# Two-layer conditioned trunk of gated recurrent mixers, layer norms and convolutional FFNs

A Trainium2 kernel in Tile, and a series of changes to it. Each change is traced through the code, then its result is given.

The kernel runs a two-layer trunk whose large products use split operands (`wh`, `wl` and high and low activations) and, in `strassen` and `proj_gen`, Winograd-style block products accumulated in PSUM. PE multiplies and transposes, ACT evacuates and splits, DVE and Pool combine and normalize, and DMAs stream weights and spill rows to DRAM tiles. Background work sits in Python lists: each `bg_step` first runs due work from `pend` and then starts one unit of `bg`, while `row_step` does the same for `rowq`. `strassen` produces the FFN blocks with two `bg_step` calls per `wino`, and `proj_gen` then runs seven products of `nj` blocks each, with one `bg_step` per block. Semaphores come from tracked tile accesses, so what the code must respect is the number of slots per tag and the order in which tiles of one tag are first written.

## The inputs

The reference program's inputs, by name, type and shape:

~~~text
x: float32 [1, 1024, 1024]
c: float32 [1, 1024]
cond_w: float32 [1024, 1024]
cond_b: float32 [1024]
ada_w: float32 [2, 1024, 6144]
ada_b: float32 [2, 6144]
ln_g: float32 [2, 2, 1024]
ln_b: float32 [2, 2, 1024]
ffn_up: float32 [2, 1024, 5632]
ffn_conv_w: float32 [2, 3, 2816]
ffn_conv_b: float32 [2, 2816]
ffn_down: float32 [2, 2816, 1024]
gdn_w_in: float32 [1024, 4112]
gdn_conv_w: float32 [4, 3072]
gdn_a_log: float32 [8]
gdn_dt_bias: float32 [8]
gdn_norm_w: float32 [128]
gdn_w_out: float32 [1024, 1024]
ret_w_in: float32 [1024, 6144]
ret_w_out: float32 [2048, 1024]
gmlp_w_in: float32 [1024, 4096]
gmlp_ln_g: float32 [2048]
gmlp_ln_b: float32 [2048]
gmlp_w_s: float32 [8, 128, 128]
gmlp_b_s: float32 [8, 128]
gmlp_w_out: float32 [2048, 1024]
sb_w_in: float32 [1024, 3072]
sb_w_out: float32 [1024, 1024]
~~~

## The kernel

This version passes the check below. Parts that the changes do not touch are left out, as marked.

~~~python
import math
from contextlib import ExitStack, nullcontext
import numpy as np
import concourse.bass as bass
from concourse import mybir
from concourse._compat import with_exitstack
F32 = mybir.dt.float32
F32R = mybir.dt.float32r
AF = mybir.ActivationFunctionType
ALU = mybir.AluOpType
AX = mybir.AxisListType
P = 128
D = 1024
S = 1024
KT = D // P
HALF = 512
NCH = S // P
GH = 8
RH = 4
F = 2816
NF = F // P
HP = 3000
ABLK = ("11", "12", "22", "S1", "S2", "S3", "S4")
ALPHA = 4.0 ** 0.25
BAL = {"r11": 0, "r12": 0, "r22": 0, "rS1": 0, "rS2": 0, "rS3": 0, "rS4": 0, "rw21": 0, "rwT1": 0, "rwT2": 0, "rwT3": 0, "rwT4": 0, "rn": 0, "rh": 1, "011": 0, "012": 0, "022": 0, "0S1": 0, "0S2": 0, "0S3": 0, "0S4": 0, "0w21": 0, "0wT1": 0, "0wT2": 0, "0wT3": 0, "0wT4": 0, "0n": 1, "0h": 0, "f11": 0, "f12": 0, "f22": 0, "fS1": 0, "fS2": 0, "fS3": 0, "fS4": 0, "fw21": 0, "fwT1": 0, "fwT2": 0, "fwT3": 0, "fwT4": 0, "fn": 1, "fh": 0, "gw": 99, "gh": 0, "gn": 3, "b1": 0, "b2": 0, "b3": 0, "b4": 0, "bT": 0, "ba": 0, "rw11": 0, "rw22": 0, "0w11": 0, "0w22": 0, "fw11": 0, "fw22": 0}
LN_EPS = 1e-5
@with_exitstack
def trunk_kernel(ctx: ExitStack, tc, A):
    nc = tc.nc
    pe, act, dve, pool, sp = nc.tensor, nc.scalar, nc.vector, nc.gpsimd, nc.sync
    cp = ctx.enter_context(tc.tile_pool(name="cp", bufs=1))
    sb = ctx.enter_context(tc.tile_pool(name="sb", bufs=1))
    ps = ctx.enter_context(tc.tile_pool(name="ps", bufs=4, space=bass.MemoryType.PSUM))
    dr = ctx.enter_context(tc.tile_pool(name="dr", bufs=1, space=bass.MemoryType.DRAM))
    BUFS = {"hTa": 8, "hTb": 8, "qkv": 20, "aux": 4, "auh": 8, "lane": 4, "cv": 4, "ada": 1,
            "wr": 2, "wh": 2, "wl": 2, "t2": 3, "sm": 14, "sm2": 6, "st": 8, "s8": 6, "S": 4, "qx": 3, "fs": 1, "xT": 2}
    def tl(tag, shape, dt=F32, name=None):
        return sb.tile(shape, dt, tag=tag, name=name or tag, bufs=BUFS[tag])
    def two(tag, dt=F32, name=None):
        if tag in ("qkv", "auh"):
            return tl(tag, [P, HALF], dt, name), tl(tag, [P, HALF], dt, name)
        t = tl(tag, [P, 2, HALF], dt, name)
        return t[:, 0], t[:, 1]
    def ct(name, shape, dt=F32):
        return cp.tile(shape, dt, tag=name, name=name)
    def acc_tile():
        return ps.tile([P, HALF], F32, tag="acc", name="acc", bufs=4)
    def mm_tile():
        return ps.tile([P, HALF], F32, tag="mm", name="mm", bufs=2)
    def sc_tile():
        return ps.tile([P, HALF], F32, tag="sc", name="sc", bufs=2)
    def acc4():
        return [acc_tile(), acc_tile(), acc_tile(), acc_tile()]
    def bc(ap, n):
        return ap.unsqueeze(2).to_broadcast([ap.shape[0], ap.shape[1], n])
    def bm(ap, n):
        return ap.unsqueeze(1).to_broadcast([ap.shape[0], n, ap.shape[1]])
    def v4(ap):
        return ap.rearrange("p (c f) -> p c f", f=P)
    def flat(ap):
        return ap.rearrange("p a b -> p (a b)")
    def hs(half):
        return slice(half * HALF, (half + 1) * HALF)
    xs = [dr.tile([S, D], F32, tag=f"xs{i}", name=f"xs{i}") for i in range(3)]
    oTd = [dr.tile([GH, P, S], F32, tag="oTd0", name="oTd0")]
    def split(dst_h, dst_l, src, eng=dve):
        act.activation(dst_h, src, AF.Copy)
        eng.tensor_tensor(dst_l, src, dst_h, ALU.subtract)
    anchor = {}
    def after(key):
        return tc.issue_after(anchor[key].ins) if key in anchor else nullcontext()
    def kn(ap):
        return ap.rearrange("p (k n) -> p k n", n=P)
    def load_w(src, tags=("wh", "wl"), raw="wr", eng=dve):
        wr = tl(raw, [P, D])
        anchor["w"] = sp.dma_start(wr, src)
        wh = tl(tags[0], [P, D], F32R, name="wh")
        wl = tl(tags[1], [P, D], F32R, name="wl")
        split(wh, wl, wr, eng)
        return kn(wh), kn(wl)
    def mm3(acc, w, k, hl, first, last, mm=pe.matmul):
        wh, wl = w
        mm(acc, wl[:, k], hl[0], start=first, stop=False)
        mm(acc, wh[:, k], hl[1], start=False, stop=False)
        mm(acc, wh[:, k], hl[0], start=False, stop=last)
    bg, pend = [], []
    bg_ps = [None]
    bg_tag = ["wr"]
    def bg_step(tile=mm_tile):
        bg_ps[0] = tile
        for p in pend:
            p[0] -= 1
        while pend and (pend[0][0] <= 0 or not bg):
            pend.pop(0)[1]()
            if not bg:
                break
        if bg:
            nxt = bg.pop(0)()
            if nxt:
                pend.append(list(nxt))
    rowq, rowp = [], []
    def row_step():
        if rowp:
            rowp.pop()()
        if rowq:
            nxt = rowq.pop(0)()
            if nxt:
                rowp.append(nxt[1])
    def gemm_feat(src, hT_, step=True):
        w = load_w(src)
        accs = [acc_tile() for _ in hT_]
        for a, ht in zip(accs, hT_):
            for k in range(KT):
                mm3(a, w, k, ht[k], k == 0, k == KT - 1)
        if step:
            bg_step(acc_tile)
        return accs
    cT = ct("cT", [P, KT])
    sp.dma_start(cT, A["cT"])
    dtb = ct("dtb", [P, GH])
    sp.dma_start(dtb, A["gdn_dt_bias"].to_broadcast([P, GH]))
    nea = ct("nea", [P, GH])
    sp.dma_start(nea, A["gdn_a_log"].to_broadcast([P, GH]))
    act.activation(nea, nea, AF.Exp)
    dve.tensor_scalar(nea, nea, -1.0, None, ALU.mult)
# ... lines 126 to 131 left out
    def col_sum(a, tile=None):
        pt = (tile or mm_tile)()
        for j in range(4 * len(a)):
            pe.matmul(pt[:, j:j + 1], a[j // 4][:, j % 4 * P:j % 4 * P + P], ones[:, 0:1], start=True, stop=True)
        return pt
    def by_cols(banks, w, v, k):
        for j, bank in enumerate(banks):
            pe.matmul(bank[:, 0:1], w[:, j * P:(j + 1) * P], v[:, k:k + 1], start=(k == 0), stop=(k == KT - 1))
# ... lines 140 to 155 left out
    def vcol(name):
        a, n = VC[name]
        return vc[:, a:a + n]
# ... lines 159 to 167 left out
    def bias_cols(i, j):
        return ada_b[:, i * 48 + j * 8:i * 48 + j * 8 + 8]
    def row_load(src, key=None, eng=sp, tag="auh"):
        t = two(tag, F32, "rowb")
        with after(key):
            for hf in range(2):
                eng.dma_start(t[hf], src[:, hs(hf)].to_broadcast([P, HALF]))
        return t
    def bg_ada(i, j, kind):
        box = {}
        def unit(nh, kp):
            wr = tl(bg_tag[0], [P, 2, HALF], name="mvw")
            c0 = j * D + nh * HALF
            sp.dma_start(wr, A["ada_w"][i, kp * 256:(kp + 1) * 256, c0:c0 + HALF].rearrange("(a p) n -> p a n", p=P))
            return 2 if bg_tag[0] == "xT" else 1, lambda: work(nh, kp, wr)
        def work(nh, kp, wr):
            if kp == 0:
                box["a"] = tl("ada", [P, HALF])
            a = box["a"]
            for kk in range(2):
                k = kp * 2 + kk
                if k == 0:
                    dve.tensor_scalar(a, wr[:, 0], e[:, 0:1], None, ALU.mult)
                else:
                    dve.scalar_tensor_tensor(a, wr[:, kk], e[:, k:k + 1], a, ALU.mult, ALU.add)
            if kp < KT // 2 - 1:
                return
            if kind == "col":
                if nh == 0:
                    vecs[i, j] = ct(f"v{i}{j}", [P, KT])
                gs = slice(4 * nh, 4 * nh + 4)
                v, b = vecs[i, j][:, gs], bias_cols(i, j)[:, gs]
                tp, pt = bg_ps[0](), tl("sm2", [P, 4], name="cs")
                for g in range(4):
                    pe.transpose(tp[:, g * P:(g + 1) * P], a[:, g * P:(g + 1) * P], ident)
                for g in range(4):
                    act.activation(a[:, g * P:(g + 1) * P], tp[:, g * P:(g + 1) * P], AF.Copy, accum_out=pt[:, g:g + 1])
                if j in (1, 2, 4):
                    dve.scalar_tensor_tensor(v, pt, 1.0, b, ALU.add, ALU.add)
                else:
                    dve.tensor_add(v, pt, b)
            else:
                if nh == 0:
                    rows[i, j] = row_load(A["ada_b"][i:i + 1, j * D:(j + 1) * D], ("x", i))
                g = rows[i, j][nh]
                pt = bg_ps[0]()
                pe.matmul(pt, ones, a, start=True, stop=True)
                dve.scalar_tensor_tensor(g, pt, 1.0, g, ALU.add, ALU.add)
        for nh in range(2):
            for kp in range(KT // 2):
                bg.append(lambda nh=nh, kp=kp: unit(nh, kp))
    def fold(i, which, ln_idx):
        sh, sc = vecs[i, 3 * which], vecs[i, 1 + 3 * which]
        g = ln_gc[:, ln_idx * 8:ln_idx * 8 + 8]
        b = ln_bc[:, ln_idx * 8:ln_idx * 8 + 8]
        scale = ct(f"fs{i}{which}", [P, KT])
        shift = ct(f"fh{i}{which}", [P, KT])
        dve.tensor_mul(scale, sc, g)
        dve.tensor_mul(shift, sc, b)
        dve.tensor_add(shift, shift, sh)
        return scale, shift
    def build_one(tag, xts, scale, shift, f, eng=dve):
        pt = mm_tile()
        for t in range(4):
            pe.transpose(pt[:, t * P:(t + 1) * P], xts[t][:, f * P:(f + 1) * P], ident)
        tmp = tl("t2", [P, HALF])
        act.activation(tmp, pt, AF.Identity, bias=shift[:, f:f + 1], scale=scale[:, f:f + 1])
        ht = two(tag, F32R, "hT")
        split(ht[0], ht[1], tmp, eng)
        return ht
    def build_hT(tag, xts, scale, shift, fr=range(KT)):
        return [build_one(tag, xts, scale, shift, f) for f in fr]
    def load_row(src, half, t, key=None, tag="lane"):
        xt = tl(tag, [P, D], name="xt")
        r0 = half * HALF + t * P
        with after(key), after("w" if key is None else None):
            sp.dma_start(xt, src[r0:r0 + P, :])
        return xt
    def mma(acc, t, a, w, first, last, mm):
        sl = slice(t * P, (t + 1) * P)
        mm(acc, a[1][:, sl], w[0], start=first, stop=False)
        mm(acc, a[0][:, sl], w[1], start=False, stop=False)
        mm(acc, a[0][:, sl], w[0], start=False, stop=last)
    def normalize(xt, mv, on_act):
        if on_act:
            dve.scalar_tensor_tensor(mv[:, 2:3], mv[:, 0:1], -1.0, mv[:, 3:4], ALU.mult, ALU.mult)
            act.activation(xt, xt, AF.Identity, bias=mv[:, 2:3], scale=mv[:, 3:4])
        else:
            dve.tensor_scalar(xt, xt, mv[:, 0:1], mv[:, 3:4], ALU.subtract, ALU.mult)
    def proj_ln(half, nk, get_hl, wsrc, xsrc, G, key=None, final=None, hooks=(), per=2, tag="lane", done=None):
        hooks = list(hooks)
        xts = []
# ... lines 260 to 272 left out
        for nh in range(2):
# ... lines 274 to 294 left out
            for t in range(4):
# ... lines 296 to 302 left out
                if nh == 1:
# ... lines 304 to 310 left out
                    else:
                        (gB, bB), dst = final
                        r0 = half * HALF + t * P
                        for h2 in range(2):
                            dve.scalar_tensor_tensor(xt[:, hs(h2)], xt[:, hs(h2)], mv[:, 0:1], gB[h2],
                                                     ALU.subtract, ALU.mult)
                            dve.scalar_tensor_tensor(xt[:, hs(h2)], xt[:, hs(h2)], mv[:, 3:4], bB[h2],
                                                     ALU.mult, ALU.add)
                            sp.dma_start(dst[r0:r0 + P, hs(h2)], xt[:, hs(h2)])
        if done:
            for k in range(nk - 4, nk):
                done(k)
        while hooks:
            hooks.pop(0)()
        return xts
    def ln_store(half, t, xts, dst, key):
        r0 = half * HALF + t * P
        anchor[key] = act.dma_start(dst[r0:r0 + P, :], xts[t])
    def gain_rows(n, key, tag="auh"):
        return [row_load(A[nm][n:n + 1, :], key, sp, tag) for nm in ("ln_g", "ln_b")]
    xg = [dr.tile([S, D], F32, tag=f"xg{i}", name=f"xg{i}") for i in range(3)]
    def bg_gain(n, src, dst, tag="lane"):
        gb = []
        def unit(c, r):
            if r == 0:
                gb[:] = [tl("auh", [P, HALF], name="gb") for _ in range(2)]
                with after("wi") if tag == "xT" else nullcontext():
                    for t, nm in zip(gb, ("ln_g", "ln_b")):
                        sp.dma_start(t, A[nm][n:n + 1, hs(c)].to_broadcast([P, HALF]))
            x = tl(tag, [P, HALF], name="xg")
            rs = slice(r * P, r * P + P)
            with after("wi") if tag == "xT" else nullcontext():
                sp.dma_start(x, src[rs, hs(c)])
            if r == 7:
                return gain(x, rs, c)
            return 1, lambda: gain(x, rs, c)
        def gain(x, rs, c):
            pool.tensor_tensor(x, x, gb[0], ALU.mult)
            pool.tensor_tensor(x, x, gb[1], ALU.add)
            (sp if tag == "lane" else pool).dma_start(dst[rs, hs(c)], x)
        for c in range(2):
            for r in range(8):
                (bg if tag == "lane" else rowq).append(lambda c=c, r=r: unit(c, r))
    def ln_hooks(half, xts, tag, vecs2, out, dst, key, npool=0):
        def build(f):
            out.append(build_one(tag, xts, *vecs2(), f, pool if f < npool else dve))
        return ([lambda f=f: build(f) for f in range(KT)]
                + [lambda t=t: ln_store(half, t, xts, dst, key) for t in range(4)])
    def build_T(B, xts, scale, shift, tags):
        tags = dict(zip(("T1", "T2", "T3", "T4", "22"), tags))
        tags["12"] = tags["T1"]
        for nm in tags:
            B[nm] = [None] * 4
        def put(nm, k, src, eng=dve):
            t = two(tags[nm], F32R, nm)
            split(t[0], t[1], src, eng)
            B[nm][k] = t
        def load(f, tag):
            pt = mm_tile()
            for t in range(4):
                pe.transpose(pt[:, t * P:(t + 1) * P], xts[t][:, f * P:(f + 1) * P], ident)
            tmp = tl(tag, [P, HALF], name="bt")
            act.activation(tmp, pt, AF.Identity, bias=shift[:, f:f + 1], scale=scale[:, f:f + 1])
            return tmp
        raw = []
# ... lines 376 to 382 left out
        def whole(b, k):
            pt = mm_tile()
            for i, x in enumerate(B[b][k]):
                pe.matmul(pt, one, x, start=(i == 0), stop=(i == 1))
            return pt
        def rest():
            for k in range(4):
                t1, b22 = raw[k]
                x11 = whole("11", k)
                dve.tensor_sub(b22, b22, t1)
                put("T3", k, b22, pool if BAL["b3"] & 1 << k else dve)
                dve.tensor_add(b22, b22, x11)
                put("T2", k, b22, pool if BAL["bT"] & 1 << k else dve)
                dve.tensor_sub(t1, t1, x11)
                put("T1", k, t1, pool if BAL["b1"] & 1 << k else dve)
                dve.tensor_sub(b22, whole("21", k), b22)
                put("T4", k, b22)
# ... lines 400 to 443 left out
    def load_first(n):
        ti = first[n]
        src = A["gdn_wab"] if ti is None else A["gdn_wqkv"][ti]
        ws.append(load_w(src, ("wh", "wl") if n < 2 else ("aux", "aux"), "hTa"))
    def mod_loads(g):
        w = mw[g] = [tl("hTb" if g < 2 else "qkv", [P, HALF] if g > 1 else [P, 2, HALF], name="mvw") for _ in range(4 if g < 2 else 8)]
        for j, t in enumerate(w):
            sp.dma_start(t, A["ada0"][g][:, 2 * j:2 * j + 2] if g < 2 else A["ada0"][g][:, j])
# ... lines 452 to 475 left out
    def turn(half, f):
        pt = mm_tile()
        for t in range(4):
            pe.transpose(pt[:, t * P:(t + 1) * P], xt[half][t][f // 4][:, f % 4 * P:(f % 4 + 1) * P], ident)
        return pt
# ... lines 481 to 556 left out
    def c64(name, dt=F32):
        return ct(name, [P, NCH, GH], dt)
    U, DT, R, St = {}, {}, {}, {}
    cj, ir = {}, {}
    RTX = {}
# ... lines 562 to 564 left out
    def pq(inst, cost):
        if pin[0] is not None:
            tc.add_manual_dep(inst.ins, pin[0].name,
# ... lines 568 to 571 left out
    def pm(out, lhsT, rhs, start=True, stop=True, cost=0.216):
        pq(pe.matmul(out, lhsT, rhs, start=start, stop=stop), cost)
    def ptr(out, src):
        pq(pe.transpose(out, src, ident), 0.109)
    def after_ev(*names):
        return ("ev", names)
    def emit(name, lat=0.0):
        events[name] = clk[0] + lat
# ... lines 580 to 614 left out
    def fx(ti, n):
        return feats[ti][n // 4][:, n % 4 * P:(n % 4 + 1) * P]
    def q4s(q4):
        return slice(q4 * 4, (q4 + 1) * 4)
    free = {"qkv": 20 - 2 * (len(first) - 1), "lane": 4, "aux": 4, "auh": 8, "t2": 3}
    def take(tag, n):
        while free[tag] < n:
            yield lambda: free[tag] >= n
        free[tag] -= n
    def give(tag, n):
        free[tag] += n
# ... lines 626 to 656 left out
    Ld = dr.tile([GH, P, S], F32, tag="Ld", name="Ld")
# ... lines 658 to 671 left out
    def t_path(p):
# ... lines 673 to 675 left out
        X = tl("lane", [P, 32, 32], name="X")
# ... lines 677 to 715 left out
        Y = tl("lane", [P, 32, 32], name="Y")
        dve.transpose(flat(Y), flat(X))
        T = tl("lane", [P, 32, 32], name="T")
# ... lines 719 to 728 left out
        RX = tl("lane", [P, 32, 32], name="RX")
        dve.transpose(flat(RX), flat(T))
        TP = tl("lane", [P, 32, 32], name="TP")
        act.activation(TP, T.rearrange("p i j -> p j i"), AF.Copy)
        TX = tl("lane", [P, 32, 32], name="TX")
# ... lines 734 to 738 left out
    def rx(h, n):
        return R[h][n // 4][:, n % 4 * P:n % 4 * P + P]
    def dx_(h, n):
        return DT[h, n // 4][:, n % 4 * P:n % 4 * P + P]
    def t_chain(p):
        heads = pairs[p]
        yield after_ev(("T", p), ("Dt", p - 1))
        RX, TX = RTX[p]
# ... lines 747 to 868 left out
    def vrx(h, n):
        return fx(2 * GH + h, n)
# ... lines 871 to 949 left out
    zd = dr.tile([GH, P, S], F32, tag="zd", name="zd")
    def ssq_late(ti):
        yield LAT["ssq"]
        ssq_tile(ti, ptr)
        emit(("f", ti), 1.0)
    def filler(items):
        for kind, ti in items:
            if kind == "h":
# ... lines 958 to 992 left out
    LAT = {"kk": 3.05, "ld": 1.14, "g1": 17.30, "gm": 2.50, "mm": 1.81, "T": 4.98, "X": 3.38, "fs": 1.3, "T0": 5.00, "t1": 1.65, "t2": 2.35, "t3": 1.34, "D": 2.67, "s1": 1.60, "s2": 1.22, "s3": 1.26, "tail": 12.31, "ssq": 9.30, "fv": 2.85}
# ... lines 994 to 998 left out
    K, V = GH, 2 * GH
# ... lines 1000 to 1009 left out
    def gate_phase(units, mixer, n, tags, early=(), held={}):
        raws = []
        for k in range(n):
# ... lines 1013 to 1024 left out
            raw = held.get(k) or two(tags[k], F32, "raw")
            for hf in range(2):
                if k not in held:
                    anchor["x", mixer] = sp.dma_start(raw[hf], oTd[mixer][k][:, hs(hf)])
                dve.tensor_tensor(raw[hf], raw[hf], gs[hf], ALU.mult)
            raws.append(raw)
        return raws
    def out_hl(raws):
        done = {}
        def get(half, k):
            hl = done.pop((half, k), None)
            if hl is None:
                hl = two("hTb", F32R, "hl")
                split(hl[0], hl[1], raws[k][half])
                if len(raws) == GH:
                    done[half, k] = hl
            return hl
        return get
    def c_of(q, a, b):
        if b is None:
            return a
        dve.tensor_tensor(b, a, b, ALU.add)
        return b
    def strassen(hT0, xts, scale, shift, items, tags=("hTb", "hTb", "qkv", "qkv", "aux"), direct=False):
        B = {"11": hT0[:4], "21": hT0[4:]}
        nblk = [0]
        nacc = [0]
        def mm_on(*a, **kw):
            return pe.matmul(*a, skip_group_check=True, **kw)
        held = {}
        def side(n, s):
            out = []
            for u in items[n][:2]:
                w = held.pop(u.offset, None) or load_w(u)
                if n == 0 and s == 0:
                    held[u.offset] = w
                X = acc_tile()
                for i, b in enumerate((("11", "21"), ("12", "22"))[s]):
                    for k in range(4):
                        mm3(X, w, k + 4 * i, B[b][k], i == 0 and k == 0, i == 1 and k == 3)
                out.append(X)
            return out
        ahead, sinks = {}, {}
        for n in (1, 0):
            X = side(n, 0)
            if direct:
                sinks[n] = items[n][2]()
                for i in range(2):
                    sinks[n](2 * i, X[i], None)
                continue
            ahead[n] = [tl("cv", [P, 516], name="ah")[:, 0:HALF] for _ in range(2)]
            for t, x in zip(ahead[n], X):
                act.activation(t, x, AF.Copy)
        rest = build_T(B, xts, scale, shift, tags)
        def block(src):
            n = nblk[0]
            nblk[0] += 1
            t = tl(("wh", "wl")[n % 2], [P, 2, HALF], F32R, name="wb")
            split(t[:, 0], t[:, 1], src)
            return kn(t[:, 0]), kn(t[:, 1])
        def prod(src, b, onto=None):
            w = block(src)
            if onto is None:
                nacc[0] += 1
                acc = (acc_tile, acc_tile, sc_tile)[nacc[0] % 3]()
            else:
                acc = onto
            for k in range(4):
                mm3(acc, w, k, B[b][k], onto is None and k == 0, k == 3, mm_on if onto is not None else pe.matmul)
            return acc
        def psub(x, y, op=ALU.subtract):
            t = mm_tile()
            dve.tensor_tensor(t, x, y, op)
            return t
        def wino(n, sink):
            ua, ub = items[n][:2]
            wa, wb = tl("wr", [P, D]), tl("wr", [P, D])
            sp.dma_start(wa, ua)
            anchor["wi"] = sp.dma_start(wb, ub)
            a11, a12, a21, a22 = wa[:, hs(0)], wa[:, hs(1)], wb[:, hs(0)], wb[:, hs(1)]
            def copy_of(X, tag="cv"):
                t = tl(tag, [P, 516] if tag == "cv" else [P, HALF], name="pc")[:, 0:HALF]
                act.activation(t, X, AF.Copy)
                return t
            X = prod(a11, "11")
            p1 = copy_of(X)
            s1 = psub(a21, a22, ALU.add)
            sink(0, prod(a12, "21"), p1)
            s2 = psub(s1, a11)
            Z = prod(s1, "T1")
            z5 = copy_of(Z)
            s4 = psub(a12, s2)
            prod(s2, "T2", X)
            u2 = copy_of(X)
            s3 = psub(a11, a21)
            prod(s4, "22", Z)
            sink(1, Z, u2)
            bg_step()
            prod(s3, "T3", X)
            u3 = copy_of(X, "t2")
            sink(3, X, z5)
            sink(2, prod(a22, "T4"), u3)
            bg_step()
            if n > 4:
                row_step()
        bg_tag[0] = "lane"
        for n in range(2):
            if not direct:
                sinks[n] = items[n][2]()
                for i in range(2):
                    sinks[n](2 * i, ahead[n][i], None)
            X = side(n, 1)
            for i in range(2):
                sinks[n](2 * i + 1, X[i], None)
            if n == 0:
                rest()
            if items[n][3]:
                items[n][3]()
        for n in range(2, len(items)):
            wino(n, items[n][2]())
            if items[n][3]:
                items[n][3]()
        bg_tag[0] = "wr"
        return B
    def ablk_of(src, tag="cv"):
        def ablk(nm, j):
            raw = tl(tag, [P, 516 if tag == "cv" else HALF], name="ar")[:, 0:HALF]
            anchor["w"] = anchor["a"] = sp.dma_start(raw, src[j, ABLK.index(nm)])
            return raw
        return ablk
    def proj_gen(nj, ablk, wsrc, slots, xsrc, G, final, ln_next, tag, ltags, dst, key, mm=pe.matmul, gate=None):
        bal = {nm: BAL[ltags[4] + nm] for nm in ABLK + ("w11", "w21", "w22", "wT1", "wT2", "wT3", "wT4", "n", "h")}
        pa = [tl("aux", [P, 2, HALF], name="pa") for _ in range(4)]
        p1 = [pa[t // 2][:, t % 2] for t in range(4)]
        p5 = [pa[2 + t // 2][:, t % 2] for t in range(4)]
        u2 = []
        box = {}
        C, X, R = {}, {}, {}
        def keep(which, j):
            t = slots[which]
            if t == "qkv":
                return tl(t, [P, HALF], name="Bw")
            if j % 2 == 0:
# ... lines 1168 to 1170 left out
        def load_b(bn, j):
            if bn not in src:
                return
            if bn == "11":
                t = C[j] = keep("c", j)
            elif bn == "T2":
                t = X[j] = keep("x", j)
            else:
                t = R[bn, j] = tl("qkv", [P, HALF], name="Br")
            m = src[bn]
            anchor["w"] = sp.dma_start(t, wsrc[(m[1] == "2") * 1, j][:, hs((m[0] == "2") * 1)])
# ... lines 1182 to 1196 left out
        def ops(an, bn, j, early):
# ... lines 1198 to 1200 left out
            last = an == "22"
            at = ltags[0] if last and j >= nj - ltags[3] else ("wl", "hTb", "wr")[n % 3] if early else ("wl", "wr")[n % 2]
            wt = ltags[1] if last and j >= nj - ltags[2] else ("wh", "hTb", "hTb")[n % 3] if early else "wh"
            a = two(at, F32R, "ab")
            split(a[0], a[1], ra, pool if j < bal[an] else dve)
            w = two(wt, F32R, "bb")
            split(w[0], w[1], rb, pool if j < bal["w" + bn] else dve)
            return a, w
        xts = [[], []]
        stats = [[], []]
        def xload(half, t):
            if half and t < 2:
                x = load_row(xsrc, half, t, tag="xT")
            elif half and final:
                x = two("auh", F32, "xt")
                r0 = HALF + t * P
                for hf in range(2):
                    with after("w"):
                        sp.dma_start(x[hf], xsrc[r0:r0 + P, hs(hf)])
            else:
                x = load_row(xsrc, half, t)
            xts[half].append(x)
            stats[half].append(tl("st", [P, 2, 6]))
        def xh(half, t, nh):
            x = xts[half][t]
            return x[nh] if isinstance(x, tuple) else x[:, hs(nh)]
        def finish(half, t, nh, c):
            dve.tensor_tensor(c, c, G[nh], ALU.mult)
            xv = xh(half, t, nh)
            dve.scalar_tensor_tensor(xv, xv, ALPHA, c, ALU.mult, ALU.add)
            dve.bn_stats(stats[half][t][:, nh], xv)
        def norm(half, t):
            xt = xts[half][t]
            mv = tl("s8", [P, 4], name="mv")
            dve.bn_aggr(mv[:, 0:2], stats[half][t])
            dve.tensor_scalar(mv[:, 2:3], mv[:, 1:2], LN_EPS, None, ALU.add)
            pool.tensor_tensor(mv[:, 3:4], mv[:, 2:3], mhalf[:, 0:1], ALU.pow)
            if final is None:
                normalize(xt, mv, bal["n"] & 1 << half)
            else:
                (gB, bB), out = final
                r0 = half * HALF + t * P
                dve.scalar_tensor_tensor(mv[:, 2:3], mv[:, 0:1], -1.0, mv[:, 3:4], ALU.mult, ALU.mult)
                lo, hi = xh(half, t, 0), xh(half, t, 1)
                act.activation(hi, hi, AF.Identity, bias=mv[:, 2:3], scale=mv[:, 3:4])
                dve.scalar_tensor_tensor(lo, lo, mv[:, 0:1], gB[0], ALU.subtract, ALU.mult)
                dve.scalar_tensor_tensor(lo, lo, mv[:, 3:4], bB[0], ALU.mult, ALU.add)
                sp.dma_start(out[r0:r0 + P, hs(0)], lo)
                dve.tensor_mul(hi, hi, gB[1])
                dve.tensor_add(hi, hi, bB[1])
                sp.dma_start(out[r0:r0 + P, hs(1)], hi)
        c11, later = [], []
        def f1(t, acc):
            act.activation(p1[t], acc, AF.Copy)
        def f2(t, acc):
            if gate:
                c = tl("qkv", [P, HALF], name="c")
                dve.tensor_add(c, acc, p1[t])
                c11.append(c)
                return
            dve.tensor_add(p1[t], acc, p1[t])
            later.append(lambda: finish(0, t, 0, p1[t]))
            later.append(lambda: norm(0, t))
        def f5(t, acc):
            act.activation(p5[t], acc, AF.Copy)
# ... lines 1266 to 1271 left out
        def f3(t, acc):
            dve.tensor_add(u2[t], acc, u2[t])
            later.append(lambda: finish(0, t, 1, u2[t]))
            if gate:
                later.append(lambda: norm(0, t))
# ... lines 1277 to 1282 left out
        def f4(t, acc):
            if gate:
                dve.tensor_add(acc, acc, p1[t])
            finish(1, t, 0, acc)
            norm(1, t)
# ... lines 1288 to 1294 left out
        def mm_on(*args, **kw):
            return pe.matmul(*args, skip_group_check=True, **kw)
        def pm_on(*args, **kw):
            pq(mm_on(*args, **kw), 0.216)
        steps = [(q[1], j) for q in prods for j in range(nj)]
        ahead = 3
        for st in steps[:ahead]:
            load_b(*st)
        hooks = []
        for p, (an, bn, fin, side, fresh) in enumerate(prods):
            if gate and p < 2 or banks[side] is None:
                banks[side] = acc4() if gate and p < 2 or side == 0 else [sc_tile(), sc_tile(), mm_tile(), mm_tile()]
                if gate and p == 1:
                    banks[0] = banks[1]
                    banks[1] = None
            accs = banks[0] if gate and p == 1 else banks[side]
            tail = []
            depth = ltags[3] if p == 6 else 2
            for j in range(nj):
                if gate and p < 2:
                    yield gate(j)
                    yield from take("qkv", 2)
                    give("qkv", 2)
                a, w = ops(an, bn, j, not gate and p < (7 if final else 5))
                with after("a"):
                    for st in steps[p * nj + j + ahead:p * nj + j + ahead + 1]:
                        load_b(*st)
                if not gate and p == 2 and j % 2 == 0 and j < 8:
                    xload(0, j // 2)
                if final and p == 3 and j % 2 == 0 and j < 8:
                    xload(1, j // 2)
                if p == 2 and j < 4 and gate:
                    xload(0, j)
                    finish(0, j, 0, c11[j])
                if j >= nj - depth:
                    tail.append((j, a, w))
                else:
                    for t in range(4):
                        mma(accs[t], t, a, w, fresh and j == 0, False, mm if p < 2 else pe.matmul if fresh else mm_on)
                        yield 0.0
                for _ in range(-(-20 // (nj - 1)) if p == 6 else 4 if p == 5 else 2):
                    if later:
                        later.pop(0)()
                if p == 5 and j > 1 and not later:
                    for _ in range(-(-16 // (nj - 2))):
                        if hooks:
                            hooks.pop(0)()
                bg_step()
            while later:
                later.pop(0)()
            if p == 5:
                while hooks:
                    hooks.pop(0)()
            if p == 6:
                pin[0] = None
            for t in range(4):
                for j, a, w in tail:
                    mma(accs[t], t, a, w, fresh and j == 0, j == nj - 1, mm if p < 2 else pm_on if p == 6 else pe.matmul if fresh else mm_on)
                fin(t, accs[t])
                yield 0.0
            if p == 1:
                yield "P2"
            if p == 4:
                hooks = [] if final else ln_hooks(0, xts[0], tag, ln_next, outs, dst, key, bal["h"])
                if not final:
                    hooks += [lambda t=t: xload(1, t) for t in range(4)]
        if not final:
            for t in range(4):
                ln_store(1, t, xts[1], dst, key)
        return outs, xts[1]
    def proj_st(g):
        while True:
            try:
                next(g)
            except StopIteration as e:
                return e.value
    def layer_tail(i, mix, wout, xsrc, x_mid, x_out, ln_next, final):
        sc2, sh2 = fold(i, 1, 2 * i)
        if i == 0:
            hT0 = []
            get = out_hl(mix)
            G1 = rows[0, 2]
            xts = proj_ln(0, GH, get, wout, xsrc, G1, ("x", i))
            hooks = ln_hooks(0, xts, "hTa", lambda: (sc2, sh2), hT0, x_mid, ("mid", i), BAL["gh"])
            xts = proj_ln(1, GH, get, wout, xsrc, G1, ("x", i), hooks=hooks)
            hooks = ln_hooks(1, xts, "hTa", lambda: (sc2, sh2), [], x_mid, ("mid", i))
            for h in hooks[KT:]:
                h()
        else:
            mix.append((sc2, sh2))
            hT0, xts = proj_st(mix[0])
        bg_ada(i, 5, "row")
        bg_gain(2 * i, x_mid, xg[i + 1], "xT")
        if i == 0:
            for j in (1, 0, 4, 3):
                bg_ada(1, j, "col")
        cw = vcol(f"ffn_conv{i}")
        cb = vcol(f"ffn_convb{i}")
        ad = dr.tile([NF // 2, 7, P, HALF], F32, tag=f"ad{i}", name=f"ad{i}")
        up = A["ffn_up"][i]
        def pair_items(fp):
            g, o = [], []
            def gate_start():
                g.extend(tl("lane", [P, D], name="g") for _ in range(2))
                def gate(q, a, b):
                    dst = g[q // 2][:, hs(q % 2)]
                    if b is None:
                        act.activation(dst, a, AF.Copy)
                    else:
                        dve.tensor_tensor(dst, a, b, ALU.add)
                return gate
            def conv():
                for q in range(4):
                    f, hf = 2 * fp + q // 2, q % 2
                    gv = g[q // 2]
                    w = cw[:, 3 * f:3 * f + 3]
                    t = tl("qkv", [P, HALF], name="o")
                    act.activation(t, gv[:, hs(hf)], AF.Copy, scale=w[:, 2:3])
                    for j in (1, 2):
                        c0 = HALF if hf else j
                        c1 = HALF * (hf + 1)
                        tv = t[:, c0 - HALF * hf:]
                        dve.scalar_tensor_tensor(tv, gv[:, c0 - j:c1 - j], w[:, 2 - j:3 - j], tv, ALU.mult, ALU.add)
                    act.activation(t, t, AF.Silu, bias=cb[:, f:f + 1])
                    o.append(t)
            def store(nm, q):
                sp.dma_start(ad[fp, ABLK.index(nm)], o[q])
            def up_start():
                seen = []
                def gated(q, a, b):
                    c = a
                    if b is not None:
                        dve.tensor_tensor(c, a, b, ALU.add)
                    dve.tensor_tensor(o[q], o[q], c, ALU.mult)
                    if q != 1:
                        store({0: "11", 2: "12", 3: "22"}[q], q)
                    seen.append(q)
                    if len(seen) == 4:
                        for d, x, y, op, nm in ((1, 1, 3, ALU.add, "S1"), (0, 1, 0, ALU.subtract, "S2"),
                                                (2, 2, 0, ALU.subtract, "S4"), (3, 3, 0, ALU.subtract, "S3")):
                            (dve if fp == 0 else pool).tensor_tensor(o[d], o[x], o[y], op)
                            store(nm, d)
                return gated
            return [(up[4 * fp], up[4 * fp + 2], gate_start, conv), (up[4 * fp + 1], up[4 * fp + 3], up_start, None)]
        strassen(hT0, xts, sc2, sh2, [it for fp in range(NF // 2) for it in pair_items(fp)])
        while rowq or rowp:
            row_step()
        slots = {"c": "hTa", "x": "qkv"}
        gb2 = gain_rows(3, ("mid", i), "hTb") if final else None
        return proj_st(proj_gen(NF // 2, ablk_of(ad, "qkv"), A["ffn_down"][i], slots, xg[i + 1], rows[i, 5],
                       (gb2, x_out) if final else None, ln_next, "hTb", ("hTb", "hTa", 8, 6, "f") if final else ("qkv", "hTa", 8, 4, "0"), x_out, ("out", i)))
    g1 = two("auh", F32, "g1")
    for nh in range(2):
        pt = mm_tile()
        for c in range(4):
            dg = tl("S", [P, P], name="dg")
            dve.tensor_scalar(dg, ident, vecs[0, 2][:, nh * 4 + c:nh * 4 + c + 1], None, ALU.mult)
            pe.matmul(pt[:, c * P:(c + 1) * P], ones, dg, start=True, stop=True)
        act.activation(g1[nh], pt, AF.Copy)
    rows[0, 2] = g1
    raws = gate_phase(A["gdn_wz"], 0, GH, ["qkv"] * GH, zearly, kept)
    fbox = {}
    def next0():
        if not fbox:
            while bg or pend:
                bg_step()
            fbox["f"] = fold(1, 0, 1)
        return fbox["f"]
    h0, xts = layer_tail(0, raws, A["gdn_wout"], xin, xs[0], xs[1], next0, False)
    dmask = tl("lane", [P, RH * P], name="dm")
    with after(("out", 0)):
# ... lines 1466 to 1478 left out
    qd = dr.tile([2, RH, 2, P, S], F32, tag="qd", name="qd")
    gd = dr.tile([16, P, S], F32, tag="gd", name="gd")
    od = dr.tile([8, 7, P, HALF], F32, tag="od", name="od")
    def rope_item(h, j):
        def start():
            c = {}
            def sink(q, a, b):
                c[q] = c_of(q, a, b)
                hf = q % 2
                if hf not in c or hf + 2 not in c:
                    return
                x1, x2 = c[hf], c[hf + 2]
                cos, sin = trig(h, j)
                m = tl("lane", [P, 2, HALF], name="rm")
                dve.tensor_mul(m[:, 0], x2, sin[hf])
                dve.tensor_mul(m[:, 1], x1, sin[hf])
                dve.tensor_mul(x1, x1, cos[hf])
                dve.tensor_mul(x2, x2, cos[hf])
                dve.tensor_sub(x1, x1, m[:, 0])
                dve.tensor_add(x2, x2, m[:, 1])
                for d, x in enumerate((x1, x2)):
                    act.dma_start(qd[j, h, d][:, hs(hf)], x)
# ... lines 1501 to 1503 left out
    def gate_item(u):
        def start():
            def sink(q, a, b):
                c = c_of(q, a, b) if b is not None else tl("cv", [P, 516], name="sg")[:, 0:HALF]
                act.activation(c, a if b is None else c, AF.Silu)
                act.dma_start(gd[u + q // 2][:, hs(q % 2)], c)
            return sink
# ... lines 1511 to 1516 left out
    B = strassen(h0, xts, sc_r, sh_r, [gate_item(0), gate_item(2)] + mixed, ("hTa", "aux", "qkv", "qkv", "hTa"), True)
# ... lines 1518 to 1610 left out
    def ret_back(h, n, po):
# ... lines 1612 to 1629 left out
        def pair_view(t):
            return t.rearrange("p (j a f) -> p a j f", a=2, f=P)
        def blk(nm):
            return od[2 * h:2 * h + 2, ABLK.index(nm), :, s4].rearrange("j p t -> p j t")
        ov = pair_view(ot)
# ... lines 1635 to 1656 left out
    RL = {"v": 2.57, "q": 5.9, "f": 3.35, "p": 0.55, "c": 2.75, "b": 3.21, "o": 4.42}
# ... lines 1658 to 1679 left out
_PARTS = [("cond_b", 8), ("ada_b", 96), ("ln_g", 32), ("ln_b", 32), ("gdn_conv", 96), ("norm_w", 1),
          ("ffn_conv0", 3 * NF), ("ffn_conv1", 3 * NF), ("ffn_convb0", NF), ("ffn_convb1", NF), ("zeta", RH)]
VC = {}
# ... lines 1683 to 1687 left out
def _units(w):
    k, n = w.shape
    return w.reshape(k // P, P, n // P, P).transpose(2, 1, 0, 3).reshape(n // P, P, (k // P) * P)
def _kunits(w):
    k, n = w.shape
    return w.reshape(k // 256, 2, P, n // HALF, HALF).transpose(3, 0, 2, 1, 4).reshape(n // HALF, k // 256, P, 1024)
def _cols(v):
    return v.reshape(-1, P).T
def _constants():
# ... lines 1697 to 1711 left out
    c["trigq"] = (tr[None] * np.tile(xi, (1, S // P))[:, None, None, :]).astype(f)
# ... lines 1713 to 1752 left out
def kernel(**inputs):
# ... lines 1754 to 1758 left out
    for name, a in _layout({k: np.asarray(v) for k, v in inputs.items()}).items():
        a = np.ascontiguousarray(a)
        arrays[f"in_{name}"] = a
        A[name] = nc.dram_tensor(f"in_{name}", a.shape, mybir.dt.from_np(a.dtype), kind="ExternalInput").ap()
    A["out"] = nc.dram_tensor("out_0_dram", (S, D), F32, kind="ExternalOutput").ap()
# ... lines 1764 to 1768 left out
~~~

## The check

Each version is built for the chip and then run in the instruction-level simulator with its race detector on. The run must end, and the outputs must be finite and agree with the reference within bounds. A version can fail by a data race (a PSUM bank conflict among them), a semaphore race, a deadlock, NaN or inf, wrong values, a read of memory that it has not written, or a refusal by the build. The simulator fills memory that was never written with NaN and refuses most reads of bytes that still belong to an earlier tile. Tile gives a tile its slot at its first write; tiles of one tag take their slots in the order in which the code first writes them, while other ready work may be reordered; a deadlock over slots is found when the kernel is built.

## Change 1, to the kernel above

~~~diff
--- before.py
+++ after.py
@@ -98,14 +98,6 @@
             nxt = bg.pop(0)()
             if nxt:
                 pend.append(list(nxt))
-    rowq, rowp = [], []
-    def row_step():
-        if rowp:
-            rowp.pop()()
-        if rowq:
-            nxt = rowq.pop(0)()
-            if nxt:
-                rowp.append(nxt[1])
     def gemm_feat(src, hT_, step=True):
         w = load_w(src)
         accs = [acc_tile() for _ in hT_]
@@ -334,13 +326,11 @@
         def unit(c, r):
             if r == 0:
                 gb[:] = [tl("auh", [P, HALF], name="gb") for _ in range(2)]
-                with after("wi") if tag == "xT" else nullcontext():
-                    for t, nm in zip(gb, ("ln_g", "ln_b")):
-                        sp.dma_start(t, A[nm][n:n + 1, hs(c)].to_broadcast([P, HALF]))
+                for t, nm in zip(gb, ("ln_g", "ln_b")):
+                    sp.dma_start(t, A[nm][n:n + 1, hs(c)].to_broadcast([P, HALF]))
             x = tl(tag, [P, HALF], name="xg")
             rs = slice(r * P, r * P + P)
-            with after("wi") if tag == "xT" else nullcontext():
-                sp.dma_start(x, src[rs, hs(c)])
+            sp.dma_start(x, src[rs, hs(c)])
             if r == 7:
                 return gain(x, rs, c)
             return 1, lambda: gain(x, rs, c)
@@ -350,7 +340,7 @@
             (sp if tag == "lane" else pool).dma_start(dst[rs, hs(c)], x)
         for c in range(2):
             for r in range(8):
-                (bg if tag == "lane" else rowq).append(lambda c=c, r=r: unit(c, r))
+                bg.append(lambda c=c, r=r: unit(c, r))
     def ln_hooks(half, xts, tag, vecs2, out, dst, key, npool=0):
         def build(f):
             out.append(build_one(tag, xts, *vecs2(), f, pool if f < npool else dve))
@@ -1100,7 +1090,7 @@
             ua, ub = items[n][:2]
             wa, wb = tl("wr", [P, D]), tl("wr", [P, D])
             sp.dma_start(wa, ua)
-            anchor["wi"] = sp.dma_start(wb, ub)
+            sp.dma_start(wb, ub)
             a11, a12, a21, a22 = wa[:, hs(0)], wa[:, hs(1)], wb[:, hs(0)], wb[:, hs(1)]
             def copy_of(X, tag="cv"):
                 t = tl(tag, [P, 516] if tag == "cv" else [P, HALF], name="pc")[:, 0:HALF]
@@ -1125,8 +1115,6 @@
             sink(3, X, z5)
             sink(2, prod(a22, "T4"), u3)
             bg_step()
-            if n > 4:
-                row_step()
         bg_tag[0] = "lane"
         for n in range(2):
             if not direct:
@@ -1209,24 +1197,11 @@
         xts = [[], []]
         stats = [[], []]
         def xload(half, t):
-            if half and t < 2:
-                x = load_row(xsrc, half, t, tag="xT")
-            elif half and final:
-                x = two("auh", F32, "xt")
-                r0 = HALF + t * P
-                for hf in range(2):
-                    with after("w"):
-                        sp.dma_start(x[hf], xsrc[r0:r0 + P, hs(hf)])
-            else:
-                x = load_row(xsrc, half, t)
-            xts[half].append(x)
+            xts[half].append(load_row(xsrc, half, t))
             stats[half].append(tl("st", [P, 2, 6]))
-        def xh(half, t, nh):
-            x = xts[half][t]
-            return x[nh] if isinstance(x, tuple) else x[:, hs(nh)]
         def finish(half, t, nh, c):
             dve.tensor_tensor(c, c, G[nh], ALU.mult)
-            xv = xh(half, t, nh)
+            xv = xts[half][t][:, hs(nh)]
             dve.scalar_tensor_tensor(xv, xv, ALPHA, c, ALU.mult, ALU.add)
             dve.bn_stats(stats[half][t][:, nh], xv)
         def norm(half, t):
@@ -1241,7 +1216,7 @@
                 (gB, bB), out = final
                 r0 = half * HALF + t * P
                 dve.scalar_tensor_tensor(mv[:, 2:3], mv[:, 0:1], -1.0, mv[:, 3:4], ALU.mult, ALU.mult)
-                lo, hi = xh(half, t, 0), xh(half, t, 1)
+                lo, hi = xt[:, hs(0)], xt[:, hs(1)]
                 act.activation(hi, hi, AF.Identity, bias=mv[:, 2:3], scale=mv[:, 3:4])
                 dve.scalar_tensor_tensor(lo, lo, mv[:, 0:1], gB[0], ALU.subtract, ALU.mult)
                 dve.scalar_tensor_tensor(lo, lo, mv[:, 3:4], bB[0], ALU.mult, ALU.add)
@@ -1321,8 +1296,6 @@
                         load_b(*st)
                 if not gate and p == 2 and j % 2 == 0 and j < 8:
                     xload(0, j // 2)
-                if final and p == 3 and j % 2 == 0 and j < 8:
-                    xload(1, j // 2)
                 if p == 2 and j < 4 and gate:
                     xload(0, j)
                     finish(0, j, 0, c11[j])
@@ -1356,8 +1329,7 @@
                 yield "P2"
             if p == 4:
                 hooks = [] if final else ln_hooks(0, xts[0], tag, ln_next, outs, dst, key, bal["h"])
-                if not final:
-                    hooks += [lambda t=t: xload(1, t) for t in range(4)]
+                hooks += [lambda t=t: xload(1, t) for t in range(4)]
         if not final:
             for t in range(4):
                 ln_store(1, t, xts[1], dst, key)
@@ -1437,8 +1409,6 @@
                 return gated
             return [(up[4 * fp], up[4 * fp + 2], gate_start, conv), (up[4 * fp + 1], up[4 * fp + 3], up_start, None)]
         strassen(hT0, xts, sc2, sh2, [it for fp in range(NF // 2) for it in pair_items(fp)])
-        while rowq or rowp:
-            row_step()
         slots = {"c": "hTa", "x": "qkv"}
         gb2 = gain_rows(3, ("mid", i), "hTb") if final else None
         return proj_st(proj_gen(NF // 2, ablk_of(ad, "qkv"), A["ffn_down"][i], slots, xg[i + 1], rows[i, 5],
~~~

The change removes `rowq` and the `wi` anchor, queues the `bg_gain` units on `bg`, and loads all second-half rows of `proj_gen` into `lane` from `hooks`. Two things are to be checked: whether each `xload(1, t)` gets a `lane` slot released by first-half work, and whether any `bg_ada` units left after layer 0's `strassen` can get `wr`, `ada` and `mm` slots inside `proj_gen`.

`xload(0, t)` fills the four `lane` slots in product 2. In `hooks`, the `xload(1, t)` calls stand behind eight builds and four `ln_store(0, t)` when `final` is None; otherwise they run only once `later` is empty, after `norm(0, t)`. First-half work frees those slots.

Layer 0 appends 8 + 16 + 32 = 56 units to `bg`. Twenty `wino` calls make 40 `bg_step` calls, so 16 units, for `j` = 4 and 3, reach `proj_gen` with `wr` loads. Product 1 is on side 1. Without a gate its bank, `[sc_tile(), sc_tile(), mm_tile(), mm_tile()]`, holds both `mm` slots at least until its `fin`.

Step 12, counted from 0, ends a half in product 1: `tp` waits for `mm`, and `a` keeps the only `ada` slot. The next unit's `a` waits for `ada`, so two `mvw` tiles keep both `wr` slots. With `early`, every third `ab` needs `wr`; it waits, its `mma` calls never run, `fin` is never reached, and `mm` stays held.

Verdict: it deadlocks.

Result: the version deadlocked.

~~~text
DeadlockException: Deadlock detected!
Tile trig_13578 (needed by I-13582, InstDMACopy from kernel.py::1447) is waiting for a slot of tag 'auh' of pool 'sb' (bufs=8); all of that tag's slots are held by rowb_7920, rowb_7921, trig_13417, trig_13418, trig_13419, trig_13420, trig_13576, trig_13577.
Tile mvw_17251 (needed by I-17252, InstDMACopy from kernel.py::173) is waiting for a slot of tag 'xT' of pool 'sb' (bufs=2); all of that tag's slots are held by mvw_17135, mvw_17180.
Tile ab_11370 (needed by I-11371, InstActivation from kernel.py::67) is waiting for a slot of tag 'wl' of pool 'sb' (bufs=2); all of that tag's slots are held by ab_11227, ab_11313.
Tile bb_11373 (needed by I-11374, InstActivation from kernel.py::67) is waiting for a slot of tag 'wh' of pool 'sb' (bufs=2); all of that tag's slots are held by bb_11230, bb_11316.
[cut]
~~~

## Change 2, to the kernel above

~~~diff
--- before.py
+++ after.py
@@ -334,13 +334,11 @@
         def unit(c, r):
             if r == 0:
                 gb[:] = [tl("auh", [P, HALF], name="gb") for _ in range(2)]
-                with after("wi") if tag == "xT" else nullcontext():
-                    for t, nm in zip(gb, ("ln_g", "ln_b")):
-                        sp.dma_start(t, A[nm][n:n + 1, hs(c)].to_broadcast([P, HALF]))
+                for t, nm in zip(gb, ("ln_g", "ln_b")):
+                    sp.dma_start(t, A[nm][n:n + 1, hs(c)].to_broadcast([P, HALF]))
             x = tl(tag, [P, HALF], name="xg")
             rs = slice(r * P, r * P + P)
-            with after("wi") if tag == "xT" else nullcontext():
-                sp.dma_start(x, src[rs, hs(c)])
+            sp.dma_start(x, src[rs, hs(c)])
             if r == 7:
                 return gain(x, rs, c)
             return 1, lambda: gain(x, rs, c)
@@ -1100,7 +1098,7 @@
             ua, ub = items[n][:2]
             wa, wb = tl("wr", [P, D]), tl("wr", [P, D])
             sp.dma_start(wa, ua)
-            anchor["wi"] = sp.dma_start(wb, ub)
+            sp.dma_start(wb, ub)
             a11, a12, a21, a22 = wa[:, hs(0)], wa[:, hs(1)], wb[:, hs(0)], wb[:, hs(1)]
             def copy_of(X, tag="cv"):
                 t = tl(tag, [P, 516] if tag == "cv" else [P, HALF], name="pc")[:, 0:HALF]
@@ -1125,8 +1123,7 @@
             sink(3, X, z5)
             sink(2, prod(a22, "T4"), u3)
             bg_step()
-            if n > 4:
-                row_step()
+            row_step()
         bg_tag[0] = "lane"
         for n in range(2):
             if not direct:
@@ -1209,24 +1206,11 @@
         xts = [[], []]
         stats = [[], []]
         def xload(half, t):
-            if half and t < 2:
-                x = load_row(xsrc, half, t, tag="xT")
-            elif half and final:
-                x = two("auh", F32, "xt")
-                r0 = HALF + t * P
-                for hf in range(2):
-                    with after("w"):
-                        sp.dma_start(x[hf], xsrc[r0:r0 + P, hs(hf)])
-            else:
-                x = load_row(xsrc, half, t)
-            xts[half].append(x)
+            xts[half].append(load_row(xsrc, half, t))
             stats[half].append(tl("st", [P, 2, 6]))
-        def xh(half, t, nh):
-            x = xts[half][t]
-            return x[nh] if isinstance(x, tuple) else x[:, hs(nh)]
         def finish(half, t, nh, c):
             dve.tensor_tensor(c, c, G[nh], ALU.mult)
-            xv = xh(half, t, nh)
+            xv = xts[half][t][:, hs(nh)]
             dve.scalar_tensor_tensor(xv, xv, ALPHA, c, ALU.mult, ALU.add)
             dve.bn_stats(stats[half][t][:, nh], xv)
         def norm(half, t):
@@ -1241,7 +1225,7 @@
                 (gB, bB), out = final
                 r0 = half * HALF + t * P
                 dve.scalar_tensor_tensor(mv[:, 2:3], mv[:, 0:1], -1.0, mv[:, 3:4], ALU.mult, ALU.mult)
-                lo, hi = xh(half, t, 0), xh(half, t, 1)
+                lo, hi = xt[:, hs(0)], xt[:, hs(1)]
                 act.activation(hi, hi, AF.Identity, bias=mv[:, 2:3], scale=mv[:, 3:4])
                 dve.scalar_tensor_tensor(lo, lo, mv[:, 0:1], gB[0], ALU.subtract, ALU.mult)
                 dve.scalar_tensor_tensor(lo, lo, mv[:, 3:4], bB[0], ALU.mult, ALU.add)
@@ -1321,8 +1305,6 @@
                         load_b(*st)
                 if not gate and p == 2 and j % 2 == 0 and j < 8:
                     xload(0, j // 2)
-                if final and p == 3 and j % 2 == 0 and j < 8:
-                    xload(1, j // 2)
                 if p == 2 and j < 4 and gate:
                     xload(0, j)
                     finish(0, j, 0, c11[j])
@@ -1356,8 +1338,7 @@
                 yield "P2"
             if p == 4:
                 hooks = [] if final else ln_hooks(0, xts[0], tag, ln_next, outs, dst, key, bal["h"])
-                if not final:
-                    hooks += [lambda t=t: xload(1, t) for t in range(4)]
+                hooks += [lambda t=t: xload(1, t) for t in range(4)]
         if not final:
             for t in range(4):
                 ln_store(1, t, xts[1], dst, key)
~~~

The change calls `row_step` after every `wino`, drops the `wi` ordering from the `bg_gain` loads, and loads all second-half rows of `proj_gen` into `lane` from `hooks`. Two things are to be checked: whether each `xload(1, t)` gets a `lane` slot released by first-half work before its first use, and whether the earlier `gb` and `x` tiles get `auh` and `xT` slots without a cycle.

`lane` has 4 slots, and `xload(0, t)` takes all four in product 2. With `final` None, `hooks` lists eight builds, four `ln_store(0, t)`, then four `xload(1, t)`, so every reader of `xts[0][t]` precedes its successor. With `final` set, the last reader is the store in `norm(0, t)`; `hooks` is popped only when `later` is empty, and `while later` precedes `while hooks`. No first-half reader needs a second-half row, and `while hooks` ends before product 5's `fin`.

`row_step` now runs 20 times for 16 units, so `rowq` empties inside `strassen`. Each call runs the earlier `gain` before starting the next `x`; for its slot the third `x` waits only for the first one's store, and two `xT` slots suffice. In `auh`, two `gb` pairs and the `rows[i, 5]` pair make 6 of 8, and `g1` is last read in `proj_ln`. The `wi` edge was only an issue order. The Trainium skill's "DMA: Bandwidth & Descriptors" orders dependent DMAs by completion semaphore, and the tracked dependency on `x_mid` supplies that wait.

Verdict: it passes the check.

Result: the version passed the check.

## Change 3, on top of change 2

~~~diff
--- before.py
+++ after.py
@@ -348,7 +348,7 @@
             (sp if tag == "lane" else pool).dma_start(dst[rs, hs(c)], x)
         for c in range(2):
             for r in range(8):
-                (bg if tag == "lane" else rowq).append(lambda c=c, r=r: unit(c, r))
+                bg.append(lambda c=c, r=r: unit(c, r))
     def ln_hooks(half, xts, tag, vecs2, out, dst, key, npool=0):
         def build(f):
             out.append(build_one(tag, xts, *vecs2(), f, pool if f < npool else dve))
~~~

The change appends every `bg_gain` unit to `bg` instead of sending the `xT` ones to `rowq`. Two things are to be checked: whether any `bg_ada` units queued behind them and left after layer 0's `strassen` can get `wr`, `ada` and `mm` slots inside `proj_gen`, and whether every row of `xg[i + 1]` is written before `xload` reads it.

In layer 0, `bg` receives 8 row units, then the 16 `bg_gain` units, then 32 column units: 56. `strassen` makes 20 `wino` calls with two `bg_step` calls each, 40 in all. The last 16 units, for `j` = 4 and 3, therefore start inside `proj_gen`, where `bg_tag[0]` is "wr".

There, product 1 is on side 1, and without a gate that side's bank holds both `mm` slots at least until product 1's `fin`. At step 12, counted from 0 (product 1, block 1), a unit with `kp` = 3 needs `tp` from `mm` and waits, keeping the single `ada` slot. The following unit's `a` waits for `ada`; its `mvw` and the next `mvw` occupy both `wr` slots. The next `ab` given `wr` waits behind them, so product 1's `mma` calls cannot finish and `mm` is never released.

The `bg_gain` units are numbers 9 to 24, so every row of `xg[i + 1]` is written in code before `xload`. The circle over `mm`, `ada` and `wr` remains.

Verdict: it deadlocks.

Result: the version deadlocked.

~~~text
DeadlockException: Deadlock detected!
Tile trig_13578 (needed by I-13582, InstDMACopy from kernel.py::1458) is waiting for a slot of tag 'auh' of pool 'sb' (bufs=8); all of that tag's slots are held by rowb_7920, rowb_7921, trig_13417, trig_13418, trig_13419, trig_13420, trig_13576, trig_13577.
Tile mvw_17251 (needed by I-17252, InstDMACopy from kernel.py::181) is waiting for a slot of tag 'xT' of pool 'sb' (bufs=2); all of that tag's slots are held by mvw_17135, mvw_17180.
Tile ab_11370 (needed by I-11371, InstActivation from kernel.py::67) is waiting for a slot of tag 'wl' of pool 'sb' (bufs=2); all of that tag's slots are held by ab_11227, ab_11313.
Tile bb_11373 (needed by I-11374, InstActivation from kernel.py::67) is waiting for a slot of tag 'wh' of pool 'sb' (bufs=2); all of that tag's slots are held by bb_11230, bb_11316.
[cut]
~~~
